# A change to a kernel

A Trainium2 kernel in Tile. Each change is traced through the code before it is run; then its result is given, and at the end why.

## The inputs

From the reference program:

~~~python
D_MODEL = 1024
BATCH = 1
SEQ = 256
DEPTH = 1
D_A = D_MODEL // 2
GMLP_GROUPS = 4
GMLP_CHUNK = 128
D_B = D_MODEL // 2
CONV_WIDTH = 31
HEAD_DIM = 64
N_HEADS = D_MODEL // 128
D_C = N_HEADS * HEAD_DIM
MOBA_BLOCK = 256
MOBA_TOPK = 3
Q_CHUNK = 128
N_BRANCH = 3
D_BRANCH = 512
W_IN_COLS = 3 * D_A + 3 * D_B + 4 * D_C + N_BRANCH * D_MODEL
ALPHA = (2 * DEPTH) ** 0.25
BETA = (8 * DEPTH) ** -0.25
LN_EPS = 1e-5
kernel_name = "hybrid_gmlp_conformer_moba_deepnorm"
_first_inputs = setup_inputs
_narrow_inputs = setup_inputs
_drawn_inputs = setup_inputs
def setup_inputs(seed: int = 0) -> dict:
    key = jax.random.key(seed)
    ks = jax.random.split(key, 16)
    f32 = jnp.float32
    cg_t = GMLP_CHUNK
    return {
        "x": jax.random.normal(ks[0], (BATCH, SEQ, D_MODEL), f32),
        "w_in": jax.random.normal(ks[1], (DEPTH, D_MODEL, W_IN_COLS), f32) * D_MODEL ** -0.5,
        "sg_w": jax.random.normal(ks[2], (DEPTH, GMLP_GROUPS, cg_t, cg_t), f32) * cg_t ** -0.5,
        "sg_b": 1.0 + 0.01 * jax.random.normal(ks[3], (DEPTH, GMLP_GROUPS, cg_t), f32),
        "v_ln_g": 1.0 + 0.02 * jax.random.normal(ks[4], (DEPTH, D_A), f32),
        "v_ln_b": 0.02 * jax.random.normal(ks[5], (DEPTH, D_A), f32),
        "conv_w": jax.random.normal(ks[6], (DEPTH, CONV_WIDTH, D_B), f32) * CONV_WIDTH ** -0.5,
        "conv_b": 0.02 * jax.random.normal(ks[7], (DEPTH, D_B), f32),
        "cv_ln_g": 1.0 + 0.02 * jax.random.normal(ks[8], (DEPTH, D_B), f32),
        "cv_ln_b": 0.02 * jax.random.normal(ks[9], (DEPTH, D_B), f32),
        "w_branch": jax.random.normal(ks[10], (DEPTH, N_BRANCH, D_BRANCH, D_MODEL), f32) * (D_BRANCH ** -0.5) * BETA,
        "w_out": jax.random.normal(ks[11], (DEPTH, D_MODEL, D_MODEL), f32) * (D_MODEL ** -0.5) * BETA,
        "ln_g": 1.0 + 0.02 * jax.random.normal(ks[12], (DEPTH, D_MODEL), f32),
        "ln_b": 0.02 * jax.random.normal(ks[13], (DEPTH, D_MODEL), f32),
    }
def setup_inputs(seed=0):
    import zlib
    import numpy as np
    out = dict(_first_inputs(seed))
    spreads = {}
    factors = {'sg_b': 8.0,
     'v_ln_g': 8.0,
     'v_ln_b': 8.0,
     'conv_b': 8.0,
     'cv_ln_g': 8.0,
     'cv_ln_b': 8.0,
     'ln_g': 2.886,
     'ln_b': 2.747}
    for name, (base, spread) in spreads.items():
        noise = np.random.default_rng([zlib.crc32(name.encode()), seed]).standard_normal(out[name].shape)
        drawn = base * np.exp(spread * noise) if base else spread * noise
        out[name] = jnp.asarray(drawn.astype(out[name].dtype))
    for name, factor in factors.items():
        out[name] = (out[name] * factor).astype(out[name].dtype)
    return out
def setup_inputs(seed=0):
    out = dict(_narrow_inputs(seed))
    wider = {'sg_b': 12.0,
     'v_ln_g': 9.47,
     'v_ln_b': 8.46,
     'cv_ln_g': 8.6,
     'cv_ln_b': 8.63,
     'ln_g': 3.24,
     'ln_b': 3.25}
    for name, times in wider.items():
        mean = out[name].mean()
        out[name] = (mean + times * (out[name] - mean)).astype(out[name].dtype)
    return out
def setup_inputs(seed=0):
    import zlib
    import numpy as np
    out = dict(_drawn_inputs(seed))
    spreads = {}
    factors = {}
    for name, (base, spread) in spreads.items():
        noise = np.random.default_rng([zlib.crc32(name.encode()), seed]).standard_normal(out[name].shape)
        drawn = base * np.exp(spread * noise) if base else spread * noise
        out[name] = jnp.asarray(drawn.astype(out[name].dtype))
    for name, factor in factors.items():
        out[name] = (out[name] * factor).astype(out[name].dtype)
    return out
~~~

## The kernel

This version passes the check below.

~~~python
from contextlib import ExitStack
import concourse.bass as bass
import concourse.tile as tile
from concourse import mybir
from concourse.masks import make_identity
from concourse._compat import with_exitstack
F32 = mybir.dt.float32
F32R = mybir.dt.float32r
BF16 = mybir.dt.bfloat16
AF = mybir.ActivationFunctionType
ALU = mybir.AluOpType
AX = mybir.AxisListType
P = 128
S = 256
D = 1024
KD = D // P
DA = 512
G = 4
H = 8
HD = 64
TAPS = 31
NCH = 4
EPS = 1e-5
ALPHA = 2.0 ** 0.25
BIG = 3.0e38
DIST = 384
WARM = 14
MIDDLE, LATE = slice(512, 704), slice(704, 1024)
CONV = 2
SPLITS = {2: 4, 3: 4, 38: 2, 39: 2, 40: 4, 41: 4}
A_U, A_V, A_G, B_VAL, B_GLU, B_G, C_Q, C_K, C_V, C_G, MERGE = [DA * i for i in range(11)]
PLAN = [
    ("tok", "a_v", A_V), ("ch", "b_glu", B_GLU), ("ch", "b_val", B_VAL), ("ch", "c_q", C_Q),
    ("ch", "c_k", C_K), ("tok", "c_v", C_V), ("tok", "a_u", A_U), ("tok", "a_g", A_G),
    ("ch", "c_g", C_G), ("ch", "b_g", B_G),
    ("tok", "m0a", MERGE), ("tok", "m0b", MERGE + 512), ("br", "br0", 0),
    ("tok", "m2a", MERGE + 2 * D), ("tok", "m2b", MERGE + 2 * D + 512), ("br", "br2", 2),
    ("tok", "m1a", MERGE + D), ("tok", "m1b", MERGE + D + 512), ("br", "br1", 1),
    ("out", "out", 0), ("out", "out", 512),
]
NW = 2 * len(PLAN)
def lay_out_weights(np, w_in, w_branch, w_out):
    parts = []
    for kind, _, c in PLAN:
        for half in range(2):
            if kind == "tok":
                a = w_in[512 * half:512 * (half + 1), c:c + 512].reshape(4, P, 1, 512)
            elif kind == "ch":
                a = w_in[:, c + 256 * half:c + 256 * (half + 1)].reshape(8, P, 2, P)
            elif kind == "br":
                a = w_branch[c][:, 512 * half:512 * (half + 1)].reshape(4, P, 1, 512)
            else:
                a = w_out[512 * half:512 * (half + 1), c:c + 512].reshape(4, P, 1, 512)
            parts.append(a.transpose(1, 2, 0, 3).reshape(P, 2048))
    return np.stack(parts)
@with_exitstack
def hybrid_kernel(ctx: ExitStack, tc: tile.TileContext, xt, x, wts, sgw, chan, rows, out):
    nc = tc.nc
    const = ctx.enter_context(tc.tile_pool(name="const", bufs=1))
    wp = ctx.enter_context(tc.tile_pool(name="wp", bufs=4))
    big = ctx.enter_context(tc.tile_pool(name="big", bufs=19))
    work = ctx.enter_context(tc.tile_pool(name="work", bufs=2))
    mm_ps = ctx.enter_context(tc.tile_pool(name="mm_ps", bufs=4, space=bass.MemoryType.PSUM))
    aux_ps = ctx.enter_context(tc.tile_pool(name="aux_ps", bufs=4, space=bass.MemoryType.PSUM))
    def one(shape, name, dt=F32):
        return const.tile(shape, dt, name=name)
    def four(shape, name, dt=F32):
        return big.tile([P, *shape], dt, name=name, tag="four")
    def steps(n, pieces):
        return [slice(n // pieces * i, n // pieces * (i + 1)) for i in range(pieces)]
    def split(hi, lo, src):
        nc.scalar.copy(hi, src)
        nc.vector.tensor_tensor(lo, src, hi.bitcast(F32), op=ALU.subtract)
    def mm3(o, s, m, start, stop):
        nc.tensor.matmul(o, s[0], m[0], start=start, stop=False)
        nc.tensor.matmul(o, s[0], m[1], start=False, stop=False)
        nc.tensor.matmul(o, s[1], m[0], start=False, stop=stop)
    xh = [four([4, S], f"xh{n}", F32R) for n in range(2)]
    xl = [four([4, S], f"xl{n}", F32R) for n in range(2)]
    raws, his, los = {}, {}, {}
    def load(i, pieces=1):
        raws[i] = wp.tile([P, 2048], F32, name="raw", bufs=3)
        for w in steps(2048, pieces):
            nc.sync.dma_start(raws[i][:, w], wts[i][:, w])
    def split_w(i, pieces=1):
        his[i] = wp.tile([P, 2048], F32R, name="hi")
        los[i] = wp.tile([P, 2048], F32R, name="lo")
        for w in steps(2048, pieces):
            split(his[i][:, w], los[i][:, w], raws[i][:, w])
    idle = one([P, S], "idle", BF16)
    nc.vector.memset(idle, 0.0)
    spare = aux_ps.tile([P, 512], F32, name="aux")
    for _ in range(WARM):
        nc.tensor.matmul(spare[:, 0:S], idle[:, 0:P], idle, start=True, stop=True)
    xr = [four([4, S], f"xr{n}") for n in range(2)]
    for i in range(2):
        raws[i] = wp.tile([P, 2048], F32, name="raw", bufs=3)
        his[i] = wp.tile([P, 2048], F32R, name="hi")
        los[i] = wp.tile([P, 2048], F32R, name="lo")
    for k in range(KD):
        q, kk = divmod(k, 4)
        w = slice(512 * kk, 512 * (kk + 1))
        nc.sync.dma_start(xr[q][:, kk], xt[:, k])
        for n in steps(512, 2 if k == 0 else 1):
            w = slice(512 * kk + n.start, 512 * kk + n.stop)
            nc.sync.dma_start(raws[q][:, w], wts[q][:, w])
    load(2, 2)
    for k in range(KD):
        q, kk = divmod(k, 4)
        w = slice(512 * kk, 512 * (kk + 1))
        with tc.manual_schedule(engines={mybir.EngineType.Activation, mybir.EngineType.DVE}):
            split(xh[q][:, kk], xl[q][:, kk], xr[q][:, kk])
            for n in steps(512, 2 if k == 0 else 1):
                w = slice(512 * kk + n.start, 512 * kk + n.stop)
                split(his[q][:, w], los[q][:, w], raws[q][:, w])
    load(3, 2)
    ident = one([P, P], "ident")
    make_identity(nc, ident)
    ch = one([P, NCH, TAPS + 4], "ch")
    sg_raw = one([P, G, P], "sg_raw")
    vec = four([2, DA], "vec")
    nc.sync.dma_start(vec.rearrange("p a d -> p (a d)"), rows[0:1024].partition_broadcast(P))
    vg, vb = vec[:, 0], vec[:, 1]
    nhalf = one([P, 2], "nhalf")
    nc.gpsimd.memset(nhalf, -0.5)
    ones = one([P, P], "ones")
    nc.gpsimd.memset(ones, 1.0 / DA)
    dist = one([P, DIST], "dist")
    nc.gpsimd.iota(dist[:, 0:P], pattern=[[-1, P]], base=0, channel_multiplier=1,
                   allow_small_or_imprecise_dtypes=True)
    nc.gpsimd.iota(dist[:, P:], pattern=[[-1, S]], base=P, channel_multiplier=1,
                   allow_small_or_imprecise_dtypes=True)
    nc.gpsimd.affine_select(out=dist[:, 0:P], in_=dist[:, 0:P], compare_op=ALU.is_ge, fill=BIG,
                            base=0, pattern=[[-1, P]], channel_multiplier=1)
    nc.gpsimd.affine_select(out=dist[:, P:], in_=dist[:, P:], compare_op=ALU.is_ge, fill=BIG,
                            base=P, pattern=[[-1, S]], channel_multiplier=1)
    glu = one([P, NCH, TAPS - 1 + S], "glu")
    nc.gpsimd.memset(glu[:, :, 0:TAPS - 1], 0.0)
    def more_loads():
        nc.sync.dma_start(ch, chan)
        nc.sync.dma_start(sg_raw, sgw)
        nc.gpsimd.affine_select(out=sg_raw, in_=sg_raw, compare_op=ALU.is_ge, fill=0.0, base=0,
                                pattern=[[0, G], [1, P]], channel_multiplier=-1)
    def rstd_of(var, name):
        n = var.shape[1]
        ve = work.tile([P, n], F32, name=name + "e")
        nc.vector.tensor_scalar(ve, var, EPS, None, op0=ALU.add)
        r = work.tile([P, n], F32, name=name)
        nc.gpsimd.tensor_tensor(r, ve, nhalf[:, 0:n], op=ALU.pow)
        return r
    def layer_norm_rows(dst, src, mean, rstd, g, b):
        nc.vector.scalar_tensor_tensor(dst, src, mean, g, op0=ALU.subtract, op1=ALU.mult)
        nc.vector.scalar_tensor_tensor(dst, dst, rstd, b, op0=ALU.mult, op1=ALU.add)
    def gemm_tok(i, cons, mid):
        pts = [mm_ps.tile([P, 512], F32, name="mm") for _ in range(2)]
        for k in range(KD):
            q, kk = divmod(k, 4)
            for n in steps(512, 2 if (i, k) == (0, 0) else 1):
                cols = slice(512 * kk + n.start, 512 * kk + n.stop)
                w = (his[i + q][:, cols], los[i + q][:, cols])
                for t in range(2):
                    mm3(pts[t][:, n], tuple(z[q][:, kk, P * t:P * (t + 1)] for z in (xh, xl)), w,
                        k == 0 and n.start == 0, k == KD - 1)
            if k == 3:
                mid()
        for t in range(2):
            cons(t, pts[t])
    def gemm_ch(i):
        pt = mm_ps.tile([P, 2, S], F32, name="mm")
        for c in range(2):
            for k in range(KD):
                cols = slice(P * (KD * c + k), P * (KD * c + k + 1))
                mm3(pt[:, c], (his[i][:, cols], los[i][:, cols]),
                    (xh[k // 4][:, k % 4], xl[k // 4][:, k % 4]), k == 0, k == KD - 1)
        return pt
    vn = four([2, DA], "vn")
    ya = four([2, DA], "ya")
    def use_a_v(t, pt):
        st = work.tile([P, 6], F32, name="st")
        nc.vector.bn_stats(st, pt)
        mv = work.tile([P, 2], F32, name="mv")
        nc.vector.bn_aggr(mv, st)
        r = rstd_of(mv[:, 1:2], "vr")
        layer_norm_rows(vn[:, t], pt, mv[:, 0:1], r, vg, vb)
    def spatial(t):
        pz = aux_ps.tile([P, G, P], F32, name="aux")
        for g in range(G):
            nc.tensor.matmul(pz[:, g], sg_raw[:, g], vn[:, t, P * g:P * (g + 1)], start=True, stop=True)
        nc.vector.tensor_tensor(ya[:, t].rearrange("p (g c) -> p g c", g=G), pz,
                                ch[:, :, TAPS + 3, None].to_broadcast([P, G, P]), op=ALU.add)
    sig = four([NCH, S], "sig")
    cv = four([NCH, S], "cv")
    def use_b_glu(h):
        def cons(pt):
            nc.scalar.activation(sig[:, 2 * h:2 * h + 2], pt, AF.Sigmoid)
        return cons
    def use_b_val(h):
        def cons(pt):
            nc.vector.tensor_tensor(glu[:, 2 * h:2 * h + 2, TAPS - 1:], pt, sig[:, 2 * h:2 * h + 2],
                                    op=ALU.mult)
        return cons
    def conv(j):
        for c in range(NCH):
            src = glu[:, c, j:j + S]
            w = ch[:, c, j:j + 1]
            if j == 0:
                nc.vector.tensor_scalar(cv[:, c], src, w, ch[:, c, TAPS:TAPS + 1], op0=ALU.mult,
                                        op1=ALU.add)
            else:
                nc.vector.scalar_tensor_tensor(cv[:, c], src, w, cv[:, c], op0=ALU.mult, op1=ALU.add)
    yh, yl = {}, {}
    gate_b, gate_c = four([NCH, S], "gate_b"), four([NCH, S], "gate_c")
    def new_y(n):
        yh[n], yl[n] = four([NCH, S], f"yh{n}", F32R), four([NCH, S], f"yl{n}", F32R)
    def over_channels(src, name):
        a = work.tile([P, 2, S], F32, name=name + "a", bufs=1)
        nc.gpsimd.tensor_tensor(a, src[:, 0:2], src[:, 2:4], op=ALU.add)
        b = work.tile([P, S], F32, name=name + "b", bufs=1)
        nc.gpsimd.tensor_tensor(b, a[:, 0], a[:, 1], op=ALU.add)
        return b
    sums = {}
    def conv_mean():
        sums[0] = over_channels(cv, "cs")
    def conv_centre():
        pm = aux_ps.tile([P, 512], F32, name="aux")
        nc.tensor.matmul(pm[:, 0:S], ones, sums[0], start=True, stop=True)
        nc.vector.tensor_tensor(cv, cv, pm[:, None, 0:S].to_broadcast([P, NCH, S]), op=ALU.subtract)
        sq = four([NCH, S], "sq")
        nc.scalar.activation(sq, cv, AF.Square)
        sums[1] = over_channels(sq, "cs")
    def conv_var():
        pv = aux_ps.tile([P, 512], F32, name="aux")
        for t in range(2):
            nc.tensor.matmul(pv[:, 2 * t:2 * t + 2], sums[1][:, P * t:P * (t + 1)], ones[:, 0:2],
                             start=True, stop=True)
        sums[2] = rstd_of(pv[:, 0:4:2], "br")
    def conv_scale():
        pr = aux_ps.tile([P, 512], F32, name="aux")
        for t in range(2):
            nc.tensor.transpose(pr[:, P * t:P * (t + 1)], sums[2][:, t:t + 1].to_broadcast([P, P]),
                                ident)
        nc.vector.tensor_tensor(cv, cv, pr[:, None, 0:S].to_broadcast([P, NCH, S]), op=ALU.mult)
    def conv_gate():
        for c in range(NCH):
            nc.scalar.activation(cv[:, c], cv[:, c], AF.Silu, bias=ch[:, c, TAPS + 2:TAPS + 3],
                                 scale=ch[:, c, TAPS + 1:TAPS + 2])
        y = four([NCH, S], "y1")
        nc.vector.tensor_tensor(y, cv, gate_b, op=ALU.mult)
        new_y(1)
        split(yh[1], yl[1], y)
    qs, kd = ([four([NCH, S], f"{n}{r}", F32R) for r in range(2)] for n in ("qs", "kd"))
    kl = four([NCH, S], "kl", F32R)
    own = (slice(0, HD), slice(HD, P))
    v = four([2, DA], "v")
    def use_q(h):
        def cons(pt):
            c = slice(2 * h, 2 * h + 2)
            for r in range(2):
                d, e = own[r], own[1 - r]
                nc.scalar.mul(qs[r][d, c], pt[d], HD ** -0.5)
                nc.vector.scalar_tensor_tensor(qs[r][e, c], pt[d], HD ** -0.5,
                                               qs[r][d, c].bitcast(F32), op0=ALU.mult,
                                               op1=ALU.subtract)
        return cons
    def use_k(h):
        def cons(pt):
            c = slice(2 * h, 2 * h + 2)
            for r in range(2):
                d, e = own[r], own[1 - r]
                split(kd[r][d, c], kl[d, c], pt[d])
                nc.scalar.copy(kd[r][e, c], pt[d])
        return cons
    def use_v(t, pt):
        nc.scalar.copy(v[:, t], pt)
    lg = [four([2, DIST], f"lg{j}") for j in range(H // 2)]
    nmax, tot, inv = (one([P, 2, H], n) for n in ("nmax", "tot", "inv"))
    parts = (slice(0, P), slice(P, DIST))
    def scores(j):
        pq = [aux_ps.tile([P, 512], F32, name="aux") for _ in range(2)]
        for r in range(2):
            d = own[r]
            for t in range(2):
                keys, ts = slice(0, P * (t + 1)), slice(P * t, P * (t + 1))
                nc.tensor.matmul(pq[r][:, parts[t]], qs[r][:, j, ts], kd[r][:, j, keys], start=True,
                                 stop=False)
                nc.tensor.matmul(pq[r][:, parts[t]], qs[r][d, j, ts], kl[d, j, keys], start=False,
                                 stop=True)
        for r in range(2):
            nc.vector.scalar_tensor_tensor(lg[j][:, r], dist, -(2.0 ** -(2 * j + r + 1.0)),
                                           pq[r][:, 0:DIST], op0=ALU.mult, op1=ALU.add)
    def softmax(j):
        hs = slice(2 * j, 2 * j + 2)
        for t in range(2):
            nc.vector.tensor_reduce(nmax[:, t, hs], lg[j][:, :, parts[t]], axis=AX.X, op=ALU.max,
                                    negate=True)
        for r in range(2):
            h = 2 * j + r
            for t in range(2):
                e = lg[j][:, r, parts[t]]
                nc.scalar.activation(e, e, AF.Exp, bias=nmax[:, t, h:h + 1],
                                     accum_out=tot[:, t, h:h + 1])
        nc.vector.reciprocal(inv[:, :, hs], tot[:, :, hs])
        for r in range(2):
            for t in range(2):
                e = lg[j][:, r, parts[t]]
                nc.scalar.mul(e, e, inv[:, t, 2 * j + r:2 * j + r + 1])
    att, turned = {}, {}
    def turn(j):
        for r in range(2):
            pt = aux_ps.tile([P, 512], F32, name="aux")
            for b in range(3):
                nc.tensor.transpose(pt[:, P * b:P * (b + 1)], lg[j][:, r, P * b:P * (b + 1)], ident)
            turned[r] = work.tile([P, DIST], F32, name="turned")
            nc.scalar.copy(turned[r], pt[:, 0:DIST])
    def values(j):
        if j % 2 == 0:
            att[j // 2] = aux_ps.tile([P, 2, S], F32, name="aux")
        for b, (keys, q) in enumerate(((0, slice(0, S)), (1, slice(P, S)))):
            for r in range(2):
                d = HD * (2 * j + r)
                w = turned[r][:, 0:S] if b == 0 else turned[r][:, S:]
                nc.tensor.matmul(att[j // 2][HD * r:HD * (r + 1), j % 2, q], v[:, keys, d:d + HD], w,
                                 start=b == 0, stop=b == 1)
        if j % 2 == 1:
            h = j // 2
            if h == 0:
                new_y(2)
            c = slice(2 * h, 2 * h + 2)
            y = work.tile([P, 2, S], F32, name="y")
            nc.vector.tensor_tensor(y, gate_c[:, c], att[h], op=ALU.mult)
            split(yh[2][:, c], yl[2][:, c], y)
    def use_a_u(t, pt):
        nc.vector.tensor_tensor(ya[:, t], ya[:, t], pt, op=ALU.mult)
    def use_a_g(t, pt):
        gate = work.tile([P, DA], F32, name="ga")
        nc.scalar.activation(gate, pt, AF.Silu)
        nc.vector.tensor_tensor(ya[:, t], ya[:, t], gate, op=ALU.mult)
    def turn_split(dst, t, src):
        pt = aux_ps.tile([P, NCH, P], F32, name="aux")
        for c in range(NCH):
            nc.tensor.transpose(pt[:, c], src[:, P * c:P * (c + 1)], ident)
        split(*(z[:, :, P * t:P * (t + 1)] for z in dst), pt)
    def turn_a(t):
        if t == 0:
            new_y(0)
        turn_split((yh[0], yl[0]), t, ya[:, t])
    def use_gate(gate):
        def for_half(h):
            return lambda pt: nc.scalar.activation(gate[:, 2 * h:2 * h + 2], pt, AF.Silu)
        return for_half
    gates, mixed, mth, mtl, xres, res = {}, {}, {}, {}, {}, {}
    def use_merge(n):
        def cons(t, pt):
            if t == 0:
                gates[n] = four([2, 512], "gate")
            nc.scalar.activation(gates[n][:, t], pt, AF.Sigmoid)
        return cons
    def branch(i, n):
        first, last = n == 0, n == 1
        for t in range(2):
            for half in range(2):
                pt = mm_ps.tile([P, 512], F32, name="mm")
                for c in range(NCH):
                    a = tuple(z[n][:, c, P * t:P * (t + 1)] for z in (yh, yl))
                    cols = slice(512 * c, 512 * (c + 1))
                    mm3(pt, a, (his[i + half][:, cols], los[i + half][:, cols]), c == 0, c == NCH - 1)
                if first and half == 0:
                    mixed[t] = four([D], f"mixed{t}")
                m, g = mixed[t][:, 512 * half:512 * (half + 1)], gates[half][:, t]
                if first:
                    nc.vector.tensor_tensor(m, g, pt, op=ALU.mult)
                else:
                    nc.vector.tensor_tensor(g, g, pt, op=ALU.mult)
                    nc.vector.tensor_tensor(m, m, g, op=ALU.add)
                if last and (t, half) != (0, 0):
                    turn_mixed(*((0, 0) if t == 0 else (half, 1 - half)))
    def turn_mixed(t, half):
        if t == 0:
            mth[half], mtl[half] = (four([NCH, S], f"mt{w}{half}", F32R) for w in "hl")
        turn_split((mth[half], mtl[half]), t, mixed[t][:, 512 * half:512 * (half + 1)])
    fin = one([P, 2, 4, 6], "fin")
    fvec = {}
    def late_loads():
        for t in range(2):
            xres[t] = four([D], f"xres{t}")
            nc.sync.dma_start(xres[t], x[P * t:P * (t + 1)])
        for n in range(2):
            fvec[n] = four([D], f"fvec{n}")
            r0 = 1024 + D * n
            nc.sync.dma_start(fvec[n], rows[r0:r0 + D].partition_broadcast(P))
    def out_part(i, t, c0, cols, n):
        pt = mm_ps.tile([P, 512], F32, name="mm")
        for k in range(KD):
            q, kk = divmod(k, 4)
            w0 = 512 * kk + c0 % 512
            w = (his[i + q][:, w0:w0 + cols], los[i + q][:, w0:w0 + cols])
            mm3(pt[:, 0:cols], tuple(z[q][:, kk, P * t:P * (t + 1)] for z in (mth, mtl)), w, k == 0,
                k == KD - 1)
        if c0 == 0:
            res[t] = four([D], f"res{t}")
        r = res[t][:, c0:c0 + cols]
        nc.vector.scalar_tensor_tensor(r, xres[t][:, c0:c0 + cols], ALPHA, pt[:, 0:cols],
                                       op0=ALU.mult, op1=ALU.add)
        nc.vector.bn_stats(fin[:, t, n], r)
    def finish(t, n):
        r = res[t]
        mv = work.tile([P, 2], F32, name="mv")
        nc.vector.bn_aggr(mv, fin[:, t, 0:n].rearrange("p a b -> p (a b)"))
        mean, rs = mv[:, 0:1], rstd_of(mv[:, 1:2], "vr")
        minus = work.tile([P, 1], F32, name="minus")
        nc.vector.tensor_scalar(minus, mean, -1.0, None, op0=ALU.mult)
        g, b = fvec[0], fvec[1]
        c = LATE
        nc.scalar.activation(r[:, c], r[:, c], AF.Identity, bias=minus)
        nc.gpsimd.tensor_tensor(r[:, c], r[:, c], g[:, c], op=ALU.mult)
        for c in (slice(0, MIDDLE.start), MIDDLE):
            nc.vector.scalar_tensor_tensor(r[:, c], r[:, c], mean, g[:, c], op0=ALU.subtract,
                                           op1=ALU.mult)
        c = MIDDLE
        nc.scalar.mul(r[:, c], r[:, c], rs)
        nc.gpsimd.tensor_tensor(r[:, c], r[:, c], b[:, c], op=ALU.add)
        for c in (slice(0, MIDDLE.start), LATE):
            nc.vector.scalar_tensor_tensor(r[:, c], r[:, c], rs, b[:, c], op0=ALU.mult, op1=ALU.add)
        nc.sync.dma_start(out[P * t:P * (t + 1), 0:MIDDLE.start], r[:, 0:MIDDLE.start])
        nc.scalar.dma_start(out[P * t:P * (t + 1), MIDDLE.start:], r[:, MIDDLE.start:])
    def output(i):
        out_part(i, 0, 0, 512, 0)
        turn_mixed(1, 1)
        out_part(i + 2, 0, 512, 512, 1)
        finish(0, 2)
        out_part(i, 1, 0, 512, 0)
        out_part(i + 2, 1, 512, 256, 1)
        out_part(i + 2, 1, 768, 256, 2)
        finish(1, 3)
    taps = iter(range(TAPS))
    def convs(n):
        for _, j in zip(range(n), taps):
            conv(j)
    def at(f, *args):
        return lambda: f(*args)
    AFTER = {
        "b_glu": ([more_loads], []),
        "b_val": ([at(spatial, 0)], [at(spatial, 1)]),
        "c_v": ([at(scores, 0), at(scores, 1), at(softmax, 0), at(softmax, 1)],
                [at(scores, 2), at(scores, 3), at(softmax, 2), at(softmax, 3)]),
        "a_g": ([], []),
        "c_g": ([at(turn, 0)], [at(turn_a, 0), at(values, 0), at(turn, 1)]),
        "b_g": ([at(turn_a, 1), at(values, 1), at(turn, 2)], [at(values, 2), at(turn, 3)]),
        "m0a": ([at(values, 3)], []),
        "m2a": ([conv_mean], []), "m2b": ([conv_centre], [conv_var]),
        "br2": ([], [conv_scale, conv_gate]),
        "m1b": ([], [late_loads]),
    }
    USE = {"a_v": use_a_v, "b_glu": use_b_glu, "b_val": use_b_val, "c_q": use_q, "c_k": use_k,
           "c_v": use_v, "a_u": use_a_u, "a_g": use_a_g, "c_g": use_gate(gate_c),
           "b_g": use_gate(gate_b)}
    def prefetch(i):
        if 3 < i + 3 < NW:
            load(i + 3)
        if i + 2 < NW:
            split_w(i + 2, SPLITS.get(i + 2, 1))
    for b, (kind, name, c) in enumerate(PLAN):
        i = 2 * b
        def after(half):
            for f in AFTER.get(name, ((), ()))[half]:
                f()
            if b >= 3:
                convs(CONV)
        if kind == "ch":
            for h in range(2):
                prefetch(i + h)
                USE[name](h)(gemm_ch(i + h))
                after(h)
        else:
            prefetch(i)
            prefetch(i + 1)
            if kind == "tok":
                gemm_tok(i, USE[name] if name in USE else use_merge("ab".index(name[2])), at(after, 0))
            elif kind == "br":
                branch(i, c)
            elif c:
                output(i - 2)
            after(1)
def kernel(**inputs):
    import numpy as _np
    import concourse.bacc as _bacc
    import concourse.tile as _tile
    from concourse import mybir as _mybir
    from concourse.bass_utils import run_bass_kernel_spmd as _run
    a = {k: _np.asarray(v) for k, v in inputs.items()}
    x = a["x"].reshape(S, D)
    chan = _np.concatenate([a["conv_w"][0], a["conv_b"], a["cv_ln_g"], a["cv_ln_b"],
                            a["sg_b"].reshape(1, DA)], axis=0)
    arrays = {
        "xt": x.T.reshape(KD, P, S).transpose(1, 0, 2),
        "x": x,
        "wts": lay_out_weights(_np, a["w_in"][0], a["w_branch"][0], a["w_out"][0]),
        "sgw": a["sg_w"][0].transpose(2, 0, 1),
        "chan": chan.reshape(TAPS + 4, NCH, P).transpose(2, 1, 0),
        "rows": _np.concatenate([a["v_ln_g"][0], a["v_ln_b"][0], a["ln_g"][0], a["ln_b"][0]]),
    }
    arrays = {f"in_{k}_dram": _np.ascontiguousarray(v) for k, v in arrays.items()}
    nc = _bacc.Bacc("TRN2", target_bir_lowering=False, num_devices=1)
    args = [nc.dram_tensor(k, v.shape, _mybir.dt.from_np(v.dtype), kind="ExternalInput").ap()
            for k, v in arrays.items()]
    out = nc.dram_tensor("out_0_dram", (S, D), F32, kind="ExternalOutput").ap()
    with _tile.TileContext(nc, schedule_with_timeline_sim=True) as tc:
        hybrid_kernel(tc, *args, out)
    r = _run(nc, [arrays], core_ids=[0])
    return r.results[0]["out_0_dram"].reshape(1, S, D)
~~~

## The check

Each version is built for the chip and then run in the instruction-level simulator with its race detector on. The run must end, and the outputs must be finite and agree with the reference within bounds. A version can fail by a data race, a semaphore race, a deadlock, NaN or inf, wrong values, a read of memory that it has not written, or a refusal by the build. The simulator fills memory that was never written with NaN and refuses most reads of bytes that still belong to an earlier tile. Tile gives a tile its slot at its first write; tiles of one tag take their slots in the order in which the code first writes them, while other ready work may be reordered; a deadlock over slots is found when the kernel is built. The race detector takes semaphore waits and drains, with what follows from them, as order. Queue order serves between TensorE's matmuls and transposes, except in the row-tile case below; on another engine it does not order a compute instruction's write after an earlier compute instruction's read, whatever the distance. It also counts as data races, when nothing orders them, two engines on one PSUM bank and 32-partition quadrant, reads included; two matmuls from different row tiles of one tiling mode into one bank and quadrant; and two Pool instructions in which different Q7 cores both read or both write the same 16 partitions, the cores being counted from each operand's start partition. A wait on an engine's compute instruction covers its earlier compute instructions. Most reads of SBUF or PSUM bytes last written under another tensor's name are refused, padding included.

## Change 1, to the kernel above

~~~diff
--- before.py
+++ after.py
@@ -26,12 +26,12 @@
 DIST = 384
 WARM = 14
 MIDDLE, LATE = slice(512, 704), slice(704, 1024)
-CONV = 2
-SPLITS = {2: 4, 3: 4, 38: 2, 39: 2, 40: 4, 41: 4}
+CONV = 3
+SPLITS = {2: 4, 3: 4, 4: 2, 38: 2, 39: 2, 40: 4, 41: 4}
 A_U, A_V, A_G, B_VAL, B_GLU, B_G, C_Q, C_K, C_V, C_G, MERGE = [DA * i for i in range(11)]
 PLAN = [
-    ("tok", "a_v", A_V), ("ch", "b_glu", B_GLU), ("ch", "b_val", B_VAL), ("ch", "c_q", C_Q),
-    ("ch", "c_k", C_K), ("tok", "c_v", C_V), ("tok", "a_u", A_U), ("tok", "a_g", A_G),
+    ("tok", "a_v", A_V), ("ch", "c_q", C_Q), ("ch", "c_k", C_K), ("ch", "b_glu", B_GLU),
+    ("ch", "b_val", B_VAL), ("tok", "c_v", C_V), ("tok", "a_u", A_U), ("tok", "a_g", A_G),
     ("ch", "c_g", C_G), ("ch", "b_g", B_G),
     ("tok", "m0a", MERGE), ("tok", "m0b", MERGE + 512), ("br", "br0", 0),
     ("tok", "m2a", MERGE + 2 * D), ("tok", "m2b", MERGE + 2 * D + 512), ("br", "br2", 2),
@@ -58,7 +58,7 @@
     nc = tc.nc
     const = ctx.enter_context(tc.tile_pool(name="const", bufs=1))
     wp = ctx.enter_context(tc.tile_pool(name="wp", bufs=4))
-    big = ctx.enter_context(tc.tile_pool(name="big", bufs=19))
+    big = ctx.enter_context(tc.tile_pool(name="big", bufs=16))
     work = ctx.enter_context(tc.tile_pool(name="work", bufs=2))
     mm_ps = ctx.enter_context(tc.tile_pool(name="mm_ps", bufs=4, space=bass.MemoryType.PSUM))
     aux_ps = ctx.enter_context(tc.tile_pool(name="aux_ps", bufs=4, space=bass.MemoryType.PSUM))
@@ -79,7 +79,7 @@
     xl = [four([4, S], f"xl{n}", F32R) for n in range(2)]
     raws, his, los = {}, {}, {}
     def load(i, pieces=1):
-        raws[i] = wp.tile([P, 2048], F32, name="raw", bufs=3)
+        raws[i] = wp.tile([P, 2048], F32, name="raw", bufs=5)
         for w in steps(2048, pieces):
             nc.sync.dma_start(raws[i][:, w], wts[i][:, w])
     def split_w(i, pieces=1):
@@ -94,7 +94,7 @@
         nc.tensor.matmul(spare[:, 0:S], idle[:, 0:P], idle, start=True, stop=True)
     xr = [four([4, S], f"xr{n}") for n in range(2)]
     for i in range(2):
-        raws[i] = wp.tile([P, 2048], F32, name="raw", bufs=3)
+        raws[i] = wp.tile([P, 2048], F32, name="raw", bufs=5)
         his[i] = wp.tile([P, 2048], F32R, name="hi")
         los[i] = wp.tile([P, 2048], F32R, name="lo")
     for k in range(KD):
@@ -119,7 +119,6 @@
     ch = one([P, NCH, TAPS + 4], "ch")
     sg_raw = one([P, G, P], "sg_raw")
     vec = four([2, DA], "vec")
-    nc.sync.dma_start(vec.rearrange("p a d -> p (a d)"), rows[0:1024].partition_broadcast(P))
     vg, vb = vec[:, 0], vec[:, 1]
     nhalf = one([P, 2], "nhalf")
     nc.gpsimd.memset(nhalf, -0.5)
@@ -136,6 +135,8 @@
                             base=P, pattern=[[-1, S]], channel_multiplier=1)
     glu = one([P, NCH, TAPS - 1 + S], "glu")
     nc.gpsimd.memset(glu[:, :, 0:TAPS - 1], 0.0)
+    def load_vec():
+        nc.sync.dma_start(vec.rearrange("p a d -> p (a d)"), rows[0:1024].partition_broadcast(P))
     def more_loads():
         nc.sync.dma_start(ch, chan)
         nc.sync.dma_start(sg_raw, sgw)
@@ -419,10 +420,11 @@
         c = MIDDLE
         nc.scalar.mul(r[:, c], r[:, c], rs)
         nc.gpsimd.tensor_tensor(r[:, c], r[:, c], b[:, c], op=ALU.add)
-        for c in (slice(0, MIDDLE.start), LATE):
+        for c, queue in ((slice(0, 256), nc.sync), (slice(256, MIDDLE.start), nc.scalar), (LATE, None)):
             nc.vector.scalar_tensor_tensor(r[:, c], r[:, c], rs, b[:, c], op0=ALU.mult, op1=ALU.add)
-        nc.sync.dma_start(out[P * t:P * (t + 1), 0:MIDDLE.start], r[:, 0:MIDDLE.start])
-        nc.scalar.dma_start(out[P * t:P * (t + 1), MIDDLE.start:], r[:, MIDDLE.start:])
+            if queue is not None:
+                queue.dma_start(out[P * t:P * (t + 1), c], r[:, c])
+        nc.sync.dma_start(out[P * t:P * (t + 1), MIDDLE.start:], r[:, MIDDLE.start:])
     def output(i):
         out_part(i, 0, 0, 512, 0)
         turn_mixed(1, 1)
@@ -439,10 +441,10 @@
     def at(f, *args):
         return lambda: f(*args)
     AFTER = {
-        "b_glu": ([more_loads], []),
-        "b_val": ([at(spatial, 0)], [at(spatial, 1)]),
-        "c_v": ([at(scores, 0), at(scores, 1), at(softmax, 0), at(softmax, 1)],
-                [at(scores, 2), at(scores, 3), at(softmax, 2), at(softmax, 3)]),
+        "a_v": ([load_vec], []), "c_q": ([more_loads], []),
+        "b_glu": ([], [at(scores, 0), at(scores, 1), at(softmax, 0), at(softmax, 1)]),
+        "b_val": ([at(scores, 2), at(scores, 3), at(softmax, 2), at(softmax, 3)], []),
+        "c_v": ([at(spatial, 0)], [at(spatial, 1)]),
         "a_g": ([], []),
         "c_g": ([at(turn, 0)], [at(turn_a, 0), at(values, 0), at(turn, 1)]),
         "b_g": ([at(turn_a, 1), at(values, 1), at(turn, 2)], [at(values, 2), at(turn, 3)]),
@@ -464,7 +466,7 @@
         def after(half):
             for f in AFTER.get(name, ((), ()))[half]:
                 f()
-            if b >= 3:
+            if b >= 5:
                 convs(CONV)
         if kind == "ch":
             for h in range(2):
~~~

### Trace

1. The hunks, in order.
 - `CONV` goes from 2 to 3, and `SPLITS` gains `4: 2`. This touches the conv trip counts and the piece count of weight half 4.
 - `PLAN` moves `c_q`, `c_k` ahead of `b_glu`, `b_val`. The kinds by position stay tok, ch, ch, ch, ch, tok.
 - `big` goes from 19 to 16 slots (tag "four", 4 KiB each).
 - `raw` goes from 3 to 5 slots of 8 KiB, at both tile calls.
 - The `vec` DMA leaves the preamble for a new function `load_vec`.
 - `finish` splits the output into columns 0:256 (sync), 256:512 (scalar) and 512:1024 (sync).
 - `AFTER` moves `load_vec`, `more_loads`, `scores`, `softmax` and `spatial`.
 - The conv guard becomes `b >= 5`.

2. Conv count: do all 31 taps run before `conv_mean`? `after` is called twice for every tok and ch entry, and once for a br entry. Entries 5 to 9 give 10 calls and 30 taps. Entry 10 (`m0a`), half 0, takes tap 30 and the iterator ends. `conv_mean` sits in `m2a`, entry 13, so `cv` is complete. The `zip(range(n), taps)` order draws from `range` first, so no tap is lost when a group ends. Tap 0 reads every channel of `glu` and `ch`. `glu[:, 2:4]` is written by `use_b_val(1)` in entry 4, and the first conv is in entry 5. That settles the guard.

3. Reads moved relative to writes.
 - `vec`: `gemm_tok(0, ...)` calls `mid()` at `k == 3`, so `load_vec` is issued before `cons(t, pts[t])`, where `use_a_v` reads `vg`, `vb`. These are views of the same tile, so the dependence is on the same name.
 - `ch` and `sg_raw`: `more_loads` runs after `c_q` half 0 (entry 1). Outside `more_loads`, the first readers are `spatial(0)` and `conv(0)` in entry 5. `more_loads` and `load_vec` are defined before the driver loop.
 - `qs`, `kd`, `kl`: written in entries 1 and 2, both halves. `scores(0)` runs after `b_glu` half 1 (entry 3), and `scores(2)`, `scores(3)`, which read channels 2 and 3, run in entry 4. `dist` is made in the preamble.
 - `v` is written in entry 5, and `values(0)` is in `c_g`, entry 8.
 - `ya`: `spatial(0)` and `spatial(1)` write it in entry 5; `use_a_u` reads it in entry 6.
 - `sig` is written in entry 3 and read in entry 4.
 Every reader follows its writer in traced order, and Tile makes the waits.

4. Can 16 "four" slots deadlock? Live tiles are counted at each first write.
 - Start: `xr0`, `xr1`, `xh0`, `xl0`, `xh1`, `xl1` make 6; `vec` and `vn` bring it to 8 at most. After `a_v`, `xr` and `vec` are done, leaving the 4 x tiles and `vn`, 5.
 - `c_q`: 7. `c_k`: `kd0`, `kd1`, `kl` make 10. `b_glu`: `sig` 11, then `lg0`, `lg1` 13.
 - `b_val` half 0: `lg2`, `lg3` make 15. After `scores(3)` the five q/k tiles go, and after half 1 `sig` goes, leaving 9.
 - `c_v`: `ya`, `cv`, `v` reach 12, and 11 once `vn` is released by `spatial(1)`.
 - `c_g`: `gate_c` 12; `turn(0)` frees `lg0`; `yh0`, `yl0` make 13; `turn(1)` leaves 12.
 - `b_g`: `gate_b` 13; `ya` is freed; `yh2`, `yl2` make 14; after `turn(3)`, 12.
 - `m0a`: `values(3)` frees `v` and `gate_c` (10), then the two gates make 12. `br0`: two `mixed` make 14, then 10.
 - `m2a`, `m2b`: two gates and `sq`, 13 at most. After `br2`, 8; then `y1`, `yh1`, `yl1` make 11 and fall to 8.
 - `m1a`, `m1b`: two gates make 10; `late_loads` adds four, 14. In `br1` the x tiles are free, so 10 plus four `mt` tiles make 14. In `output`, `res0` and `res1` reach 12.
 The maximum is 15 against 16, so each first write has a slot that only earlier traced work must release. The old count of 19 could not have been a rotation either, since the x tiles outlive more than 19 successors; slots come from a free pool.

5. Could a sync-queue DMA waiting for a slot block the loads that would free it? `load_vec` is the seventh tile of the tag, so it needs no release. The `late_loads` DMAs depend only on work whose weights (up to half 35) were loaded earlier; `load(39)` comes later in the code. No cycle arises.

6. Raw, hi and lo. `prefetch(i)` still loads `i + 3` and splits `i + 2`, and the kinds by position are unchanged, so the hi/lo cadence over 4 slots is unchanged. Five raw slots only loosen the wait. `split_w(4, 2)` halves 2048 into 0:1024 and 1024:2048, which covers everything.

7. Space per partition, in bytes: `wp` (5 + 4 + 4) x 8192 = 106496; `big` 16 x 4096 = 65536; `const` about 10650; `work` about 14500 (`csa`, `csb`, and two each of `turned`, `ga`, `y`, plus small ones). The total is near 197200. The Trainium skill's SBUF page puts the usable space at about 208 KiB, 212992, so some 15 KB remain, enough for padding of small tiles.

8. PSUM. `scores` holds two aux banks, and two calls fill the four; the vector reads free them. In `b_val` half 0 `scores(2)` waits only for reads of `scores(0)`. `spatial` takes one aux bank each time. `att` is allocated only from `c_g` on, as before. `gemm_ch` uses a separate mm bank. No held aux bank crosses the moved calls, so no bank cycle exists. Each matmul pair and its bank are unchanged.

9. `finish`: is each DMA issued after its bytes are final? Columns 0:512 are centred by the first loop's `slice(0, MIDDLE.start)`, then scaled as 0:256 and 256:512, each followed by its own DMA. Columns 512:704 end with the Pool add, 704:1024 with the LATE pass, and the last DMA follows both. The three ranges tile 0:1024 without overlap. The DMA skill page says that completion is not FIFO on a queue, but these write disjoint output bytes, so no order is needed; the reads of `r` wait on the traced vector and Pool writes. DMA from sync and scalar is legal.

10. Weighing. Nothing was found that reads early or loses a tap. The riskiest change is the slot cut; it peaks at 15 of 16 at `lg3`, and the release of `sig` and the q/k tiles does not depend on anything later. Same-engine write-after-read on newly shared slots is covered by Tile's release of each tile, which depends on all its accessors. The forecast is that the version passes.

Verdict before the run: it passes the check (chance of passing: 90 in 100).

### Result

The version passed the check.

## Why change 1 passed

A near version read memory that it had not written, or went out of bounds:

~~~text
RuntimeError: Attempt to read data for sbuf tensor glu_205 (id: 28) accessed memory that's partially uninitialized
~~~

From that version to this one (the hunks that bear on the fault; 8 others are left out):

~~~diff
--- before.py
+++ after.py
@@ -465,5 +467,5 @@
             for f in AFTER.get(name, ((), ()))[half]:
                 f()
-            if b >= 4:
+            if b >= 5:
                 convs(CONV)
         if kind == "ch":
~~~

The easiest place to break is where the convolution starts. Each `conv(j)` loops `for c in range(NCH)` and reads `glu[:, c, j:j + S]` in all four channels, while `use_b_val(h)` writes only `glu[:, 2 * h:2 * h + 2, TAPS - 1:]`. The reordered `PLAN` puts `b_val` at entry 4, and a `ch` entry calls `after(h)` after each half. In the passing version `if b >= 5:` holds `conv(0)` back until entry 5, when both halves are written. Tile orders only what is traced: a read traced before its write gets no wait for it.

The near version guards with `if b >= 4:`; its `PLAN` is not printed, and since no hunk on `PLAN` is listed as bearing on the fault, its order is taken to be the same. After half 0 of `b_val` it runs `convs(CONV)`, and tap 0 at channel 2 reads columns 0 to 255, of which only 0 to 29 come from the memset. The message names `glu_205` as "partially uninitialized", which fits; the reading instruction is likely this one, as the message does not name it. The rule is the message's and the simulator's refusal of unwritten bytes; the code decides the order. In the first kernel `b_val` was entry 2 and `if b >= 3:` protected it.

Slots also hold: a recount peaks at 15 of 16.

On a chip. No chip run of this version is shown, and a pass in the simulator leaves that open.

The trace in hindsight. The forecast was right. Step 2 decided it: "the first conv is in entry 5", after `use_b_val(1)` in entry 4. Its tap count recounts: ten calls of three taps, then tap 30 in `m0a`.

Step 4 has a false count: "In `output`, `res0` and `res1` reach 12". With the gates, `yh1`, `yl1` and `mixed0` released, nine remain before `res0` (four `mt`, two `xres`, two `fvec`, `mixed1`); `res0` makes 10; `mixed1` is then freed by `turn_mixed(1, 1)` and `xres0` by the second `out_part` of row tile 0, so `res1` makes 9 at most. The bound of 16 stands.

Step 10 calls the slot cut the riskiest change, while the near version's run shows a failure at the convolution guard. The pass settles the slot and space doubts for the build.

To carry over. When a plan of stages is reordered and later work is gated by a stage index, recompute the index so that the first gated read comes after every half of the producer, since a reader traced before its writer gets no wait for it.
